# A change to a kernel

A Trainium2 kernel in Tile for eight cores. Each change is traced through the code before it is run; then its result is given, and at the end why.

## The inputs

From the reference program:

~~~python
D_MODEL = 1024
BATCH = 1
SEQ = 512
DEPTH = 1
MIX_WIDTH = D_MODEL
POOL_WIDTH = MIX_WIDTH // 2
SGU_WIDTH = MIX_WIDTH - POOL_WIDTH
POOL_WINDOWS = (2, 4, 8, 16)
N_POOL_GROUPS = len(POOL_WINDOWS)
POOL_GROUP_DIM = POOL_WIDTH // N_POOL_GROUPS
SGU_HEADS = 4
SGU_HEAD_DIM = SGU_WIDTH // SGU_HEADS
SGU_CHUNK = 128
IN_WIDTH = POOL_WIDTH + 2 * SGU_WIDTH
PEER_HEADS = 8
PEER_N_KEYS = 128
PEER_N_EXPERTS = PEER_N_KEYS * PEER_N_KEYS
PEER_D_QUERY = 256
PEER_D_HALF = PEER_D_QUERY // 2
PEER_TOPK = 16
PEER_TOKEN_BLOCK = 128
NORM_EPS = 1e-6
kernel_name = "hybrid_pool_sgu_peer_block"
_drawn_inputs = setup_float32
def setup_float32(seed: int = 0) -> dict:
    key = jax.random.key(0)
    ks = jax.random.split(key, 20)
    f32 = jnp.float32
    L = DEPTH
    def nrm(k, shape, scale):
        return jax.random.normal(k, shape, f32) * scale
    def gain(k, shape):
        return 1.0 + 0.02 * jax.random.normal(k, shape, f32)
    return {
        "x": jax.random.normal(ks[0], (BATCH, SEQ, D_MODEL), f32),
        "norm_mix": gain(ks[1], (L, D_MODEL)),
        "w_in": nrm(ks[2], (L, D_MODEL, IN_WIDTH), D_MODEL ** -0.5),
        "pool_w": nrm(ks[3], (L, N_POOL_GROUPS, POOL_GROUP_DIM, POOL_GROUP_DIM), POOL_GROUP_DIM ** -0.5),
        "pool_scale": gain(ks[4], (L, N_POOL_GROUPS, POOL_GROUP_DIM)),
        "sgu_ln_g": gain(ks[5], (L, SGU_HEADS, SGU_HEAD_DIM)),
        "sgu_ln_b": nrm(ks[6], (L, SGU_HEADS, SGU_HEAD_DIM), 0.02),
        "sgu_w": nrm(ks[7], (L, SGU_HEADS, SGU_CHUNK, SGU_CHUNK), SGU_CHUNK ** -0.5),
        "sgu_b": gain(ks[8], (L, SGU_HEADS, SGU_CHUNK)),
        "out_norm_pool": gain(ks[9], (L, POOL_WIDTH)),
        "out_norm_sgu": gain(ks[10], (L, SGU_WIDTH)),
        "w_out": nrm(ks[11], (L, MIX_WIDTH, D_MODEL), MIX_WIDTH ** -0.5),
        "norm_ffn": gain(ks[12], (L, D_MODEL)),
        "peer_wq": nrm(ks[13], (L, D_MODEL, PEER_HEADS * PEER_D_QUERY), D_MODEL ** -0.5),
        "peer_keys": nrm(ks[14], (L, 2, PEER_N_KEYS, PEER_D_HALF), PEER_D_HALF ** -0.5),
        "peer_u": nrm(ks[15], (L, PEER_N_EXPERTS, D_MODEL), D_MODEL ** -0.5),
        "peer_v": nrm(ks[16], (L, PEER_N_EXPERTS, D_MODEL), PEER_TOPK ** -0.5),
        "norm_final": gain(ks[17], (D_MODEL,)),
    }
def setup_float32(seed=0):
    import zlib
    import numpy as np
    out = dict(_drawn_inputs(seed))
    spreads = {}
    factors = {'norm_mix': 2.708,
     'pool_scale': 13.423,
     'sgu_ln_g': 32.23,
     'sgu_ln_b': 31.297,
     'sgu_b': 24.341,
     'out_norm_pool': 13.339,
     'out_norm_sgu': 12.338,
     'norm_ffn': 14.993,
     'norm_final': 8.3}
    for name, (base, spread) in spreads.items():
        noise = np.random.default_rng([zlib.crc32(name.encode()), seed]).standard_normal(out[name].shape)
        drawn = base * np.exp(spread * noise) if base else spread * noise
        out[name] = __import__('jax').numpy.asarray(drawn.astype(out[name].dtype))
    for name, factor in factors.items():
        out[name] = (out[name] * factor).astype(out[name].dtype)
    return out
def setup_inputs():
    return {k: jnp.asarray(v).astype(jnp.bfloat16) for k, v in setup_float32(0).items()}
~~~

## The kernel

This version passes the check below. Lines that stand in the diff are not repeated here, as marked.

~~~python
import contextlib
import numpy as np
import ml_dtypes
import concourse.bass as bass
from concourse import mybir
F = mybir.ActivationFunctionType
A = mybir.AluOpType
BF = mybir.dt.bfloat16
F32 = mybir.dt.float32
I32 = mybir.dt.int32
GROUPS = [list(range(8))]
EPS = 1e-6
CH = ("core_a", "core_b", "hbm")
WINS = (2, 4, 8, 16)
def input_shard_spec():
    return {
        "peer_u": (None, CH, None),
        "peer_v": (None, CH, None),
        "peer_wq": (None, None, CH),
    }
def _tables():
    tab = np.zeros((8, 128, 320), np.float32)
    for c in range(8):
        for g, w in enumerate(WINS):
            for t in range(64):
                cnt = min(c * 64 + t + 1, w)
                for back in range(cnt):
                    s = t - back
# ... lines 29 to 43 stand in the diff
    out = outs[0]
    x = ins["x"][0]
    tab_d = nc.inline_tensor(_tables(), name="tab")
    st_d = nc.inline_tensor(_statics(), name="stat")
    x1_d = nc.dram_tensor("x1_d", [64, 1024], F32)
    def after(dma, inst):
        tc.add_manual_dep(dma.ins, inst.ins.name, mybir.DependencyInfo(mybir.DependencyClass.Sync, mybir.DependencyReason.DATA), reason="load order")
    with contextlib.ExitStack() as es:
        cp = es.enter_context(tc.sbuf_pool(name="cp", bufs=1))
        wk = es.enter_context(tc.sbuf_pool(name="wk", bufs=2))
# ... lines 54 to 72 stand in the diff
                src = src.rearrange("(k p) -> k p", p=128)
# ... lines 74 to 82 stand in the diff
        nc.sync.dma_start(out=tab[:], in_=tab_d[bass.ds(pid * 128, 128), :])
# ... lines 84 to 91 stand in the diff
        nc.sync.dma_start(out=w_u[:], in_=wi[:, :, 512:1024])
        wpool = cp.tile([128, 4, 128], BF, name="wpool")
        nc.sync.dma_start(out=wpool[:], in_=ins["pool_w"][0].rearrange("g c d -> c g d"))
        wo = ins["w_out"][0].rearrange("(k p) n -> p k n", p=128)
        w_o = []
        for n in range(2):
            t = big.tile([128, 8, 512], BF, name=f"w_o{n}", tag="b8")
            for i in range(2):
                nc.sync.dma_start(out=t[:, 4 * i:4 * i + 4, :], in_=wo[:, 4 * i:4 * i + 4, n * 512:(n + 1) * 512])
            w_o.append(t)
        wq = cp.tile([128, 8, 256], BF, name="wq")
        nc.sync.dma_start(out=wq[:], in_=ins["peer_wq"][0].rearrange("(k p) n -> p k n", p=128))
        uv = ins["peer_u"][0].rearrange("(a b) d -> b a d", b=128)
        vv = ins["peer_v"][0].rearrange("(a b) d -> b a d", b=128)
        uT = cp.tile([128, 16, 8, 128], BF, name="uT")
        u_nat, v_sb = [], []
        def load_u(i):
            t = big.tile([128, 4, 1024], BF, name=f"u_nat{i}", tag="b8")
            u_nat.append(t)
            return nc.sync.dma_start(out=t[:], in_=uv[:, 4 * i:4 * i + 4, :])
        def load_v(i):
            t = big.tile([128, 4, 1024], BF, name=f"v_sb{i}", tag="b8")
            v_sb.append(t)
            return nc.sync.dma_start(out=t[:], in_=vv[:, 4 * i:4 * i + 4, :])
        keys = cp.tile([128, 2, 128], BF, name="keys")
        nc.sync.dma_start(out=keys[:], in_=ins["peer_keys"][0].rearrange("p k d -> k p d"))
# ... lines 118 to 167 stand in the diff
            nc.vector.bn_stats(st[:, h, :], gv[:, h, :])
        for h in range(4):
            nc.vector.bn_aggr(ag[:, h, :], st[:, h, :])
        riv = wk.tile([128, 4], F32, name="riv", bufs=1)
        rstd(riv[:], ag[:, :, 1], 1.0, 128)
        vn = wk.tile([128, 4, 128], BF, name="vn", bufs=1)
        for h in range(4):
            nc.vector.tensor_scalar(vn[:, h, :], gv[:, h, :], ag[:, h, 0:1], riv[:, h:h + 1], op0=A.subtract, op1=A.mult)
        pw = pp.tile([128, 4, 64], BF, name="pw", tag="tp")
        for h in range(4):
            nc.tensor.transpose(pw[:, h, :], ws[:, h].rearrange("t a s -> t (a s)"), ident[0:64, 0:64])
        wsT = cp.tile([128, 4, 64], BF, name="wsT")
        nc.vector.tensor_tensor(wsT[:], pw[:], tab[:, 256:320].unsqueeze(1).to_broadcast([128, 4, 64]), op=A.mult)
        px = pp.tile([128, 2, 4, 64], F32, name="px", tag="mm", bufs=4)
        nc.tensor.matmul(px[:, 0], lhsT=ones[:], rhs=wsT[:], start=True, stop=True)
        nc.tensor.matmul(px[:, 1], lhsT=ones[0:1, :], rhs=bs[:], start=True, stop=True)
        Xb = cp.tile([128, 4, 64], F32, name="Xb")
        nc.vector.tensor_tensor(Xb[:], px[:, 0], gain("sgu_ln_b", 4).unsqueeze(2).to_broadcast([128, 4, 64]), op=A.mult)
# ... lines 186 to 194 stand in the diff
        dT = wk.tile([128, 4, 64], BF, name="dT", bufs=1)
        nc.scalar.copy(dT[:], pd[:])
        pa = pp.tile([128, 4, 64], F32, name="pa", tag="mm", bufs=4)
        for g in range(4):
            nc.tensor.matmul(pa[:, g, :], lhsT=wpool[:, g, :], rhs=dT[:, g, :], start=True, stop=True)
# ... lines 200 to 208 stand in the diff
        ym = wk.tile([128, 8, 64], F32, name="ym", bufs=1)
        mixT = cp.tile([128, 8, 64], BF, name="mixT")
        sqT = cp.tile([128, 8, 64], BF, name="sqT")
        pss = pp.tile([64, 2], F32, name="pss", tag="tp")
        inv2 = wk.tile([64, 2], F32, name="inv2", bufs=1)
        def finish(i, nm):
            sl = slice(4 * i, 4 * i + 4)
            nc.vector.tensor_tensor(mixT[:, sl, :], ym[:, sl, :], gain(nm, 4).unsqueeze(2).to_broadcast([128, 4, 64]), op=A.mult)
            nc.scalar.activation(sqT[:, sl, :], ym[:, sl, :], F.Square)
            for g in range(4):
                nc.tensor.matmul(pss[:, i:i + 1], lhsT=sqT[:, 4 * i + g, :], rhs=ones[:, 0:1], start=g == 0, stop=g == 3)
            rstd(inv2[:, i:i + 1], pss[:, i:i + 1], 1.0 / 512, 64)
        nc.vector.tensor_tensor(ym[:, 0:4, :], pa[:], gain("pool_scale", 4).unsqueeze(2).to_broadcast([128, 4, 64]), op=A.mult)
        finish(0, "out_norm_pool")
        for h in range(4):
# ... lines 224 to 231 stand in the diff
            cs = slice(n * 512, (n + 1) * 512)
            for i in range(2):
# ... lines 234 to 254 stand in the diff
            n = cc.remote_dma_broadcast_einops(hall[:], h2T[:], remote_sem=recv, repeat="R p k t -> S p R k t")
            cc.wait_inc(recv, n, acquire=[hall[:]])
        def u_transposes(e):
            pt = pp.tile([128, 8, 128], BF, name="ptu", tag="tp")
            for k in range(8):
                nc.tensor.transpose(pt[:, k, :], u_nat[e // 4][:, e % 4, k * 128:(k + 1) * 128], ident)
            if e % 2 == 0:
                nc.scalar.copy(uT[:, e], pt[:])
            else:
                nc.vector.tensor_copy(uT[:, e], pt[:])
        pk = pp.tile([128, 2, 128], BF, name="pk", tag="tp")
        for p in range(2):
# ... lines 267 to 300 stand in the diff
                row = sk[:, tt, p, :].bitcast(F32)
                nc.vector.max(V[:, tt, p, 0:8], row)
                rep = wk.tile([128, 128], F32, name="rep", bufs=3)
                nc.vector.match_replace(rep[:], V[:, tt, p, 0:8], row, -3.0e38)
                nc.vector.max(V[:, tt, p, 8:16], rep[:])
        GR = ((0, 1, 0, 16), (1, 3, 16, 8), (4, 4, 40, 3), (8, 8, 52, 1))
        NC_ = 60
        mneg = wk.tile([128, 4], F32, name="mneg", bufs=1)
        nc.vector.tensor_tensor(mneg[:], V[:, :, 0, 0], V[:, :, 1, 0], op=A.add)
        v1c = wk.tile([128, 4, 16], F32, name="v1c", bufs=1)
        nc.vector.tensor_tensor(v1c[:], V[:, :, 0, :], mneg[:].unsqueeze(2).to_broadcast([128, 4, 16]), op=A.subtract)
        Vi = V[:].bitcast(I32)
        ia = wk.tile([128, 4, 16], I32, name="ia", bufs=1)
        ib = wk.tile([128, 4, 16], I32, name="ib", bufs=1)
        nc.vector.tensor_scalar(ia[:], Vi[:, :, 0, :], 127, 7, op0=A.bitwise_and, op1=A.logical_shift_left)
        nc.vector.tensor_scalar(ib[:], Vi[:, :, 1, :], 127, None, op0=A.bitwise_and)
        cand = wk.tile([128, 4, NC_], F32, name="cand", bufs=1)
        code = wk.tile([128, 4, NC_], I32, name="code", bufs=1)
        for (i0, ni, o, nj) in GR:
            def grp(t, first):
                if first:
                    return t[:, :, i0:i0 + ni].unsqueeze(3).to_broadcast([128, 4, ni, nj])
                return t[:, :, 0:nj].unsqueeze(2).to_broadcast([128, 4, ni, nj])
            dst = cand[:, :, o:o + ni * nj].rearrange("p t (i j) -> p t i j", j=nj)
            nc.vector.tensor_tensor(dst, grp(v1c, True), grp(V[:, :, 1, :], False), op=A.add)
            dsc = code[:, :, o:o + ni * nj].rearrange("p t (i j) -> p t i j", j=nj)
            nc.vector.tensor_tensor(dsc, grp(ia, True), grp(ib, False), op=A.bitwise_or)
        ec = wk.tile([128, 4 * NC_], F32, name="ec", bufs=1)
        nc.scalar.activation(ec[:], cand[:].rearrange("p t c -> p (t c)"), F.Exp)
        pkd = wk.tile([128, 4, NC_], I32, name="pkd", bufs=1)
        nc.vector.scalar_tensor_tensor(pkd[:].rearrange("p t c -> p (t c)"), ec[:].bitcast(I32), -16384,
                                       code[:].rearrange("p t c -> p (t c)"), op0=A.bitwise_and, op1=A.bitwise_or)
        P16 = wk.tile([128, 4, 16], F32, name="P16", bufs=1)
        for tt in range(4):
            row = pkd[:, tt, :].bitcast(F32)
            nc.vector.max(P16[:, tt, 0:8], row)
            rep = wk.tile([128, NC_], F32, name="rep2", bufs=3)
            nc.vector.match_replace(rep[:], P16[:, tt, 0:8], row, -1.0)
            nc.vector.max(P16[:, tt, 8:16], rep[:])
        Pi = P16[:].bitcast(I32)
        gi = wk.tile([128, 4, 16], I32, name="gi", bufs=1)
        nc.vector.tensor_scalar(gi[:], Pi, -16384, None, op0=A.bitwise_and)
        Z = wk.tile([128, 4], F32, name="Z", bufs=1)
        nc.vector.tensor_reduce(Z[:], gi[:].bitcast(F32), axis=mybir.AxisListType.X, op=A.add)
        rz = wk.tile([128, 4], F32, name="rz", bufs=1)
        nc.vector.reciprocal(rz[:], Z[:])
        ab = wk.tile([128, 2, 4, 16], I32, name="ab", bufs=1)
        nc.vector.tensor_scalar(ab[:, 0], Pi, 7, 127, op0=A.logical_shift_right, op1=A.bitwise_and)
        nc.vector.tensor_scalar(ab[:, 1], Pi, 127, None, op0=A.bitwise_and)
        rt = wk.tile([128, 4, 3, 16], BF, name="rt", bufs=1)
        nc.vector.tensor_copy(rt[:, :, 0:2, :].rearrange("p t v k -> p v t k"), ab[:])
        nc.vector.tensor_tensor(rt[:, :, 2, :], gi[:].bitcast(F32), rz[:].unsqueeze(2).to_broadcast([128, 4, 16]), op=A.mult)
        prt = pp.tile([48, 4, 128], BF, name="prt", tag="tp")
        for tt in range(4):
            nc.tensor.transpose(prt[:, tt, :], rt[:, tt].rearrange("p v k -> p (v k)"), ident)
        rT = cp.tile([48, 512], BF, name="rT")
        nc.vector.tensor_copy(rT[:], prt[:].rearrange("p t c -> p (t c)"))
        own = cp.tile([128, 3, 64], BF, name="own")
        with tc.collective(replica_groups=GROUPS, shared_outs=[own[:]], sems=1) as cc:
# ... lines 360 to 395 stand in the diff
                u_transposes(e)
            pa_ = pp.tile([128, 512], F32, name="pa_", tag="mm", bufs=4)
# ... lines 398 to 444 stand in the diff
~~~

## The check

Each version is built for the chip and then run in the instruction-level simulator with its race detector on. The run must end, and the outputs must be finite and agree with the reference within bounds. A version can fail by a data race, a semaphore race, a deadlock, NaN or inf, wrong values, a read of memory that it has not written, or a refusal by the build. The simulator fills memory that was never written with NaN and refuses most reads of bytes that still belong to an earlier tile. Tile gives a tile its slot at its first write; tiles of one tag take their slots in the order in which the code first writes them, while other ready work may be reordered; a deadlock over slots is found when the kernel is built.

## Change 1, to the kernel above

~~~diff
--- before.py
+++ after.py
@@ -29,15 +29,15 @@
                     tab[c, s if s >= 0 else 80 + s, g * 64 + t] += 1.0 / cnt
                 tab[c, t, g * 64 + t] -= 1.0
         for t in range(64):
+            tab[c, 0:t + 1, 256 + t] = 1.0
             if c % 2:
-                tab[c, 0:64, 256 + t] = 1.0
-            tab[c, 64:64 + t + 1, 256 + t] = 1.0
+                tab[c, 64:128, 256 + t] = 1.0
     return tab.reshape(8 * 128, 320).astype(ml_dtypes.bfloat16)
 def _statics():
-    st = np.zeros((128, 256), np.float32)
+    st = np.zeros((128, 192), np.float32)
     st[:, 0:128] = np.eye(128)
-    for p in range(128):
-        st[p, 128 + p // 8 * 8:128 + p // 8 * 8 + 8] = 1.0
+    for p in range(64):
+        st[p, 128 + p % 16:192:16] = 1.0
     return st.astype(ml_dtypes.bfloat16)
 def kernel(tc, ins, outs):
     nc = tc.nc
@@ -54,19 +54,26 @@
         big = es.enter_context(tc.sbuf_pool(name="big", bufs=8))
         pp = es.enter_context(tc.psum_pool(name="pp", bufs=2))
         nc.scalar.preload_act_table(F.Gelu)
+        VO = {}
+        stat = cp.tile([128, 192], BF, name="stat")
+        nc.scalar.dma_start(out=stat[:], in_=st_d[:, :])
+        ident = stat[:, 0:128]
+        vec0 = cp.tile([8, 128], BF, name="vec0")
+        nc.scalar.dma_start(out=vec0[:], in_=ins["norm_mix"][0].rearrange("(k p) -> k p", p=128))
+        nc.scalar.preload_act_table(F.Gelu)
+        wi = ins["w_in"][0].rearrange("(k p) n -> p k n", p=128)
+        w_v = big.tile([128, 8, 512], BF, name="w_v", tag="b8")
+        nc.sync.dma_start(out=w_v[:, 0:4, :], in_=wi[:, 0:4, 1024:1536])
         pid = nc.sync.partition_id()
-        stat = cp.tile([128, 256], BF, name="stat")
-        nc.gpsimd.dma_start(out=stat[:], in_=st_d[:, :])
-        ident = stat[:, 0:128]
         xc = cp.tile([128, 1024], BF, name="xc")
-        xh = cp.tile([16, 1024], BF, name="xh")
-        nc.sync.dma_start(out=xc[64:128, :], in_=x[bass.ds(pid * 64, 64), :])
-        nc.sync.dma_start(out=xc[0:64, :], in_=x[bass.ds(((pid // 2) * 2 + (pid + 1) % 2) * 64, 64), :])
-        nc.sync.dma_start(out=xh[:], in_=x[bass.ds(((pid + 7) % 8) * 64 + 48, 16), :])
-        vecs = cp.tile([36, 128], BF, name="vecs")
-        VO = {}
+        xh = cp.tile([80, 1024], BF, name="xh")
+        nc.sync.dma_start(out=xc[0:64, :], in_=x[bass.ds(pid * 64, 64), :])
+        nc.sync.dma_start(out=xc[64:128, :], in_=x[bass.ds(((pid // 2) * 2 + (pid + 1) % 2) * 64, 64), :])
+        nc.sync.dma_start(out=xh[64:80, :], in_=x[bass.ds(((pid + 7) % 8) * 64 + 48, 16), :])
+        nc.sync.dma_start(out=w_v[:, 4:8, :], in_=wi[:, 4:8, 1024:1536])
+        vecs = cp.tile([28, 128], BF, name="vecs")
         o = 0
-        for nm, n in (("norm_mix", 8), ("pool_scale", 4), ("sgu_ln_g", 4), ("sgu_ln_b", 4), ("out_norm_pool", 4), ("out_norm_sgu", 4), ("norm_ffn", 8)):
+        for nm, n in (("sgu_ln_g", 4), ("sgu_ln_b", 4), ("pool_scale", 4), ("out_norm_pool", 4), ("out_norm_sgu", 4), ("norm_ffn", 8)):
             VO[nm] = o
             src = ins[nm][0]
             if len(src.shape) == 1:
@@ -74,9 +81,6 @@
             nc.gpsimd.dma_start(out=vecs[o:o + n, :], in_=src)
             o += n
         NV = o
-        wi = ins["w_in"][0].rearrange("(k p) n -> p k n", p=128)
-        w_v = big.tile([128, 8, 512], BF, name="w_v", tag="b8")
-        nc.sync.dma_start(out=w_v[:], in_=wi[:, :, 1024:1536])
         w_p = big.tile([128, 8, 512], BF, name="w_p", tag="b8")
         nc.sync.dma_start(out=w_p[:], in_=wi[:, :, 0:512])
         tab = cp.tile([128, 320], BF, name="tab")
@@ -84,8 +88,8 @@
         ws = cp.tile([64, 4, 2, 64], BF, name="ws")
         wsv = ins["sgu_w"][0].rearrange("h t s -> t h s")
         half = pid % 2
-        nc.sync.dma_start(out=ws[:, :, 1, :], in_=wsv[bass.ds(half * 64, 64), :, bass.ds(half * 64, 64)])
-        nc.sync.dma_start(out=ws[:, :, 0, :], in_=wsv[bass.ds(half * 64, 64), :, bass.ds(((pid + 1) % 2) * 64, 64)])
+        nc.sync.dma_start(out=ws[:, :, 0, :], in_=wsv[bass.ds(half * 64, 64), :, bass.ds(half * 64, 64)])
+        nc.sync.dma_start(out=ws[:, :, 1, :], in_=wsv[bass.ds(half * 64, 64), :, bass.ds(((pid + 1) % 2) * 64, 64)])
         bs = cp.tile([1, 4, 64], BF, name="bs")
         nc.sync.dma_start(out=bs[:], in_=ins["sgu_b"][0:1, :, bass.ds(half * 64, 64)])
         w_u = big.tile([128, 8, 512], BF, name="w_u", tag="b8")
@@ -118,50 +122,55 @@
         load_u(0)
         load_u(1)
         ones = cp.tile([128, 128], BF, name="ones")
-        nc.gpsimd.memset(ones[:], 1.0)
+        nc.vector.memset(ones[:], 1.0)
+        onesf = cp.tile([64, 128], F32, name="onesf")
+        nc.vector.memset(onesf[:], 1.0)
         mhalf = cp.tile([128, 8], F32, name="mhalf")
-        nc.gpsimd.memset(mhalf[:], -0.5)
+        nc.vector.memset(mhalf[:], -0.5)
         iota_k = cp.tile([128, 128], I32, name="iota_k")
         nc.gpsimd.iota(iota_k[:], [[1, 128]], channel_multiplier=0)
-        iota2 = cp.tile([128, 128, 16], BF, name="iota2")
-        nc.gpsimd.iota(iota2[:], [[1, 128], [0, 16]], channel_multiplier=0, allow_small_or_imprecise_dtypes=True)
-        pv = pp.tile([128, NV], BF, name="pv", tag="tp")
-        nc.tensor.transpose(pv[:], vecs[0:NV, :], ident[0:NV, 0:NV])
-        gains = cp.tile([128, NV], F32, name="gains")
-        nc.vector.tensor_copy(gains[:], pv[:])
+        pv0 = pp.tile([128, 8], BF, name="pv0", tag="tp")
+        nc.tensor.transpose(pv0[:], vec0[:], ident[0:8, 0:8])
+        g_mix = cp.tile([128, 8], F32, name="g_mix")
+        nc.vector.tensor_copy(g_mix[:], pv0[:])
         def gain(nm, n):
             return gains[:, VO[nm]:VO[nm] + n]
         def rstd(dst, ss, scale, rows):
             tmp = wk.tile([128, 8], F32, name="rs_t")
             n = ss.shape[-1]
             nc.vector.tensor_scalar(tmp[0:rows, 0:n], ss, scale, EPS, op0=A.mult, op1=A.add)
-            nc.gpsimd.tensor_tensor(dst, tmp[0:rows, 0:n], mhalf[0:rows, 0:n], op=A.pow)
-        hT = cp.tile([128, 8, 144], BF, name="hT")
-        def norm_T(src, rows, c0):
-            sq = wk.tile([128, 1024], BF, name="sq")
-            ss = wk.tile([128, 1], F32, name="ss")
-            if rows == 128:
-                nc.scalar.activation(sq[0:rows, :], src[:], F.Square, accum_out=ss[0:rows, :])
-            else:
-                nc.vector.scalar_tensor_tensor(sq[0:rows, :], src[:], 1.0, src[:], op0=A.mult, op1=A.mult, accum_out=ss[0:rows, :])
-            iv = wk.tile([128, 1], F32, name="iv")
-            rstd(iv[0:rows, :], ss[0:rows, :], 1.0 / 1024, rows)
-            h = wk.tile([128, 1024], BF, name="h")
-            nc.vector.tensor_scalar(h[0:rows, :], src[:], iv[0:rows, :], None, op0=A.mult)
-            pt = pp.tile([128, 8, 128], BF, name="pt", tag="tp")
-            for k in range(8):
-                nc.tensor.transpose(pt[:, k, 0:rows], h[0:rows, k * 128:(k + 1) * 128], ident[0:rows, 0:rows])
-            nv = 5 if rows == 128 else 8
-            nc.vector.tensor_tensor(hT[:, 0:nv, c0:c0 + rows], pt[:, 0:nv, 0:rows], gain("norm_mix", 8)[:, 0:nv].unsqueeze(2).to_broadcast([128, nv, rows]), op=A.mult)
-            for k in range(nv, 8):
-                nc.scalar.activation(hT[:, k, c0:c0 + rows], pt[:, k, 0:rows], F.Copy, scale=gain("norm_mix", 8)[:, k:k + 1])
-        norm_T(xc, 128, 0)
-        norm_T(xh, 16, 128)
+            return nc.gpsimd.tensor_tensor(dst, tmp[0:rows, 0:n], mhalf[0:rows, 0:n], op=A.pow)
+        ssx = cp.tile([128, 2], F32, name="ssx")
+        nc.vector.memset(ssx[:], 1.0)
+        sqx = wk.tile([128, 1024], BF, name="sqx", tag="sq")
+        nc.scalar.activation(sqx[:], xc[:], F.Square, accum_out=ssx[:, 0:1])
+        sqh = wk.tile([128, 1024], BF, name="sqh", tag="sq")
+        nc.vector.scalar_tensor_tensor(sqh[64:80, :], xh[64:80, :], 1.0, xh[64:80, :], op0=A.mult, op1=A.mult, accum_out=ssx[64:80, 1:2])
+        nc.vector.tensor_copy(ssx[0:64, 1:2], ssx[0:64, 0:1])
+        pt = pp.tile([128, 8, 128], BF, name="pt", tag="tp")
+        pth = pp.tile([128, 8, 16], BF, name="pth", tag="g")
+        for k in range(8):
+            nc.tensor.transpose(pt[:, k, :], xc[:, k * 128:(k + 1) * 128], ident)
+        for k in range(8):
+            nc.tensor.transpose(pth[:, k, :], xh[64:80, k * 128:(k + 1) * 128], ident[64:80, 64:80])
+        hv = cp.tile([128, 8, 128], BF, name="hv")
+        nc.vector.tensor_tensor(hv[:], pt[:], g_mix[:].unsqueeze(2).to_broadcast([128, 8, 128]), op=A.mult)
+        hp = cp.tile([128, 8, 80], BF, name="hp")
+        ivx = cp.tile([128, 2], F32, name="ivx")
+        rstd(ivx[:], ssx[:], 1.0 / 1024, 128)
+        nc.scalar.copy(hp[:, :, 0:64], hv[:, :, 0:64])
+        nc.vector.tensor_tensor(hp[:, :, 64:80], pth[:], g_mix[:].unsqueeze(2).to_broadcast([128, 8, 16]), op=A.mult)
+        dg = cp.tile([64, 64], F32, name="dg")
+        nc.vector.tensor_scalar(dg[:], ident[0:64, 0:64], ivx[0:64, 0:1], None, op0=A.mult)
+        pv = pp.tile([128, NV], BF, name="pv", tag="tp")
+        nc.tensor.transpose(pv[:], vecs[0:NV, :], ident[0:NV, 0:NV])
+        gains = cp.tile([128, NV], F32, name="gains")
+        nc.vector.tensor_copy(gains[:], pv[:])
         pz = pp.tile([128, 512], F32, name="pz", tag="mm", bufs=4)
         for k in range(8):
-            nc.tensor.matmul(pz[:], lhsT=hT[:, k, 0:128], rhs=w_v[:, k, :], start=k == 0, stop=k == 7)
+            nc.tensor.matmul(pz[:], lhsT=hv[:, k, :], rhs=w_v[:, k, :], start=k == 0, stop=k == 7)
         gv = wk.tile([128, 4, 128], F32, name="gv", bufs=1)
-        nc.scalar.activation(gv[:].rearrange("p h c -> p (h c)"), pz[:], F.Gelu)
+        nc.scalar.activation(gv[:].rearrange("p h c -> p (h c)"), pz[:], F.Gelu, scale=ivx[:, 0:1])
         st = wk.tile([128, 4, nc.vector.BN_STATS_DIM], F32, name="st", bufs=1)
         ag = wk.tile([128, 4, nc.vector.BN_AGGR_DIM], F32, name="ag", bufs=1)
         for h in range(4):
@@ -186,9 +195,9 @@
         nc.vector.tensor_tensor(Xb[:], Xb[:], px[:, 1], op=A.add)
         pz2 = pp.tile([128, 512], F32, name="pz2", tag="mm", bufs=4)
         for k in range(8):
-            nc.tensor.matmul(pz2[0:80, :], lhsT=hT[:, k, 64:144], rhs=w_p[:, k, :], start=k == 0, stop=k == 7)
+            nc.tensor.matmul(pz2[0:80, :], lhsT=hp[:, k, :], rhs=w_p[:, k, :], start=k == 0, stop=k == 7)
         p_sb = wk.tile([80, 512], BF, name="p_sb", bufs=1)
-        nc.scalar.copy(p_sb[:], pz2[0:80, :])
+        nc.scalar.activation(p_sb[:], pz2[0:80, :], F.Copy, scale=ivx[0:80, 1:2])
         pd = pp.tile([128, 4, 64], F32, name="pd", tag="mm", bufs=4)
         for g in range(4):
             nc.tensor.matmul(pd[:, g, :], lhsT=p_sb[:, g * 128:(g + 1) * 128], rhs=tab[0:80, g * 64:(g + 1) * 64], start=True, stop=True)
@@ -200,9 +209,14 @@
         pu = pp.tile([128, 4, 64], F32, name="pu", tag="mm", bufs=4)
         for c in range(4):
             for k in range(8):
-                nc.tensor.matmul(pu[:, c, :], lhsT=w_u[:, k, c * 128:(c + 1) * 128], rhs=hT[:, k, 64:128], start=k == 0, stop=k == 7)
+                nc.tensor.matmul(pu[:, c, :], lhsT=w_u[:, k, c * 128:(c + 1) * 128], rhs=hv[:, k, 0:64], start=k == 0, stop=k == 7)
+        pib = pp.tile([128, 64], F32, name="pib", tag="g")
+        nc.tensor.matmul(pib[:], lhsT=onesf[:], rhs=dg[:], start=True, stop=True)
+        ivb = cp.tile([128, 64], F32, name="ivb")
+        nc.scalar.copy(ivb[:], pib[:])
         gu = wk.tile([128, 4, 64], F32, name="gu", bufs=1)
-        nc.scalar.activation(gu[:], pu[:], F.Gelu)
+        nc.vector.tensor_tensor(gu[:], pu[:], ivb[:].unsqueeze(1).to_broadcast([128, 4, 64]), op=A.mult)
+        nc.scalar.activation(gu[:], gu[:], F.Gelu)
         pm = pp.tile([128, 4, 64], F32, name="pm", tag="mm", bufs=4)
         for h in range(4):
             nc.tensor.matmul(pm[:, h, :], lhsT=vn[:, h, :], rhs=wsT[:, h, :], start=True, stop=True)
@@ -224,8 +238,6 @@
             nc.vector.scalar_tensor_tensor(ym[:, 4 + h, :], pm[:, h, :], gain("sgu_ln_g", 4)[:, h:h + 1], Xb[:, h, :], op0=A.mult, op1=A.add)
         nc.vector.tensor_tensor(ym[:, 4:8, :], ym[:, 4:8, :], gu[:], op=A.mult)
         finish(1, "out_norm_sgu")
-        x0 = cp.tile([64, 1024], BF, name="x0")
-        nc.gpsimd.dma_start(out=x0[:], in_=xc[64:128, :])
         x1 = cp.tile([64, 1024], F32, name="x1")
         ssn = wk.tile([64, 2], F32, name="ssn", bufs=1)
         for n in range(2):
@@ -234,21 +246,21 @@
                 po = pp.tile([128, 512], F32, name="po", tag="mm", bufs=4)
                 for g in range(4):
                     nc.tensor.matmul(po[0:64, :], lhsT=mixT[:, 4 * i + g, :], rhs=w_o[n][:, 4 * i + g, :], start=g == 0, stop=g == 3)
-                nc.vector.scalar_tensor_tensor(x1[:, cs], po[0:64, :], inv2[:, i:i + 1], x0[:, cs] if i == 0 else x1[:, cs], op0=A.mult, op1=A.add)
+                nc.vector.scalar_tensor_tensor(x1[:, cs], po[0:64, :], inv2[:, i:i + 1], xc[0:64, cs] if i == 0 else x1[:, cs], op0=A.mult, op1=A.add)
             sq = wk.tile([128, 1024], BF, name="sq")
             nc.scalar.activation(sq[0:64, 0:512], x1[:, cs], F.Square, accum_out=ssn[:, n:n + 1])
         ss = wk.tile([128, 1], F32, name="ss")
-        nc.vector.tensor_tensor(ss[0:64, :], ssn[:, 0:1], ssn[:, 1:2], op=A.add)
+        nc.vector.scalar_tensor_tensor(ss[0:64, :], ssn[:, 0:1], 1024 * EPS, ssn[:, 1:2], op0=A.add, op1=A.add)
         iv = wk.tile([128, 1], F32, name="iv")
-        rstd(iv[0:64, :], ss[0:64, :], 1.0 / 1024, 64)
+        nc.gpsimd.tensor_tensor(iv[0:64, :], ss[0:64, :], mhalf[0:64, 0:1], op=A.pow)
         h2 = wk.tile([64, 1024], BF, name="h2", tag="h")
-        nc.vector.tensor_scalar(h2[:, 0:512], x1[:, 0:512], iv[0:64, :], None, op0=A.mult)
-        nc.scalar.activation(h2[:, 512:1024], x1[:, 512:1024], F.Copy, scale=iv[0:64, :])
+        nc.vector.tensor_scalar(h2[:, 0:512], x1[:, 0:512], iv[0:64, :], 32.0, op0=A.mult, op1=A.mult)
+        nc.vector.tensor_scalar(h2[:, 512:1024], x1[:, 512:1024], iv[0:64, :], 32.0, op0=A.mult, op1=A.mult)
         pt = pp.tile([128, 8, 64], BF, name="pt2", tag="tp")
         for k in range(8):
             nc.tensor.transpose(pt[:, k, :], h2[:, k * 128:(k + 1) * 128], ident[0:64, 0:64])
         h2T = cp.tile([128, 8, 64], BF, name="h2T")
-        nc.vector.tensor_tensor(h2T[:], pt[:], gain("norm_ffn", 8).unsqueeze(2).to_broadcast([128, 8, 64]), op=A.mult)
+        h2T_op = nc.vector.tensor_tensor(h2T[:], pt[:], gain("norm_ffn", 8).unsqueeze(2).to_broadcast([128, 8, 64]), op=A.mult)
         hall = cp.tile([128, 8, 8, 64], BF, name="hall")
         with tc.collective(replica_groups=GROUPS, shared_outs=[hall[:]], sems=1) as cc:
             (recv,) = cc.sems
@@ -267,34 +279,40 @@
             nc.tensor.transpose(pk[:, p, :], keys[:, p, :], ident)
         keysT = cp.tile([128, 2, 128], BF, name="keysT")
         nc.scalar.copy(keysT[:], pk[:])
+        wqk = cp.tile([128, 8, 2, 128], BF, name="wqk")
+        for p in range(2):
+            pt = pp.tile([128, 8, 128], BF, name="ptw", tag="tp")
+            for k in range(8):
+                nc.tensor.transpose(pt[:, k, :], wq[:, k, p * 128:(p + 1) * 128], ident)
+            wqT = wk.tile([128, 8, 128], BF, name="wqT", tag="h")
+            nc.scalar.copy(wqT[:], pt[:])
+            for j in range(2):
+                pq = pp.tile([128, 4, 128], F32, name="pq", tag="mm", bufs=4)
+                for k in range(4):
+                    nc.tensor.matmul(pq[:, k, :], lhsT=wqT[:, 4 * j + k, :], rhs=keysT[:, p, :], start=True, stop=True)
+                nc.scalar.copy(wqk[:, 4 * j:4 * j + 4, p, :], pq[:])
         for e in range(8):
             u_transposes(e)
-        qT = cp.tile([128, 2, 512], BF, name="qT")
+        sk = cp.tile([128, 4, 2, 128], I32, name="sk")
         first_q = None
-        for p in range(2):
-            pq = pp.tile([128, 512], F32, name="pq", tag="mm", bufs=4)
+        for tt in range(4):
+            ht = wk.tile([128, 8, 2, 64], BF, name="ht", tag="h")
+            nc.vector.tensor_copy(ht[:], hall[:, 2 * tt:2 * tt + 2].rearrange("p r k t -> p k r t"))
+            psc = pp.tile([128, 2, 128], F32, name="psc", tag="mm", bufs=4)
             for k in range(8):
-                m = nc.tensor.matmul(pq[:], lhsT=wq[:, k, p * 128:(p + 1) * 128], rhs=hall[:, :, k, :], start=k == 0, stop=k == 7)
+                m = nc.tensor.matmul(psc[:], lhsT=ht[:, k].rearrange("p r t -> p (r t)"), rhs=wqk[:, k], start=k == 0, stop=k == 7)
                 first_q = first_q or m
-            if p == 0:
-                nc.scalar.copy(qT[:, p, :], pq[:])
-            else:
-                nc.vector.tensor_copy(qT[:, p, :], pq[:])
+            nc.vector.scalar_tensor_tensor(sk[:, tt], psc[:].bitcast(I32), -128, iota_k[:].unsqueeze(1).to_broadcast([128, 2, 128]), op0=A.bitwise_and, op1=A.bitwise_or)
+        after(nc.sync.dma_start(out=x1_d[:, :], in_=x1[:]), first_q)
         for i in (2, 3):
             after(load_u(i), first_q)
         for i in (0, 1):
             after(load_v(i), first_q)
-        sk = cp.tile([128, 4, 2, 128], I32, name="sk")
-        for j in range(2):
-            psc = pp.tile([128, 2, 2, 128], F32, name="psc", tag="mm", bufs=4)
-            for i in range(2):
-                for p in range(2):
-                    tt = 2 * j + i
-                    nc.tensor.matmul(psc[:, i, p, :], lhsT=qT[:, p, tt * 128:(tt + 1) * 128], rhs=keysT[:, p, :], start=True, stop=True)
-            nc.vector.scalar_tensor_tensor(
-                sk[:, 2 * j:2 * j + 2].rearrange("p i q k -> p (i q) k"),
-                psc[:].rearrange("p i q k -> p (i q) k").bitcast(I32), -128,
-                iota_k[:].unsqueeze(1).to_broadcast([128, 4, 128]), op0=A.bitwise_and, op1=A.bitwise_or)
+        xr = cp.tile([64, 4, 256], F32, name="xr")
+        nf = cp.tile([64, 256], BF, name="nf")
+        for c in range(4):
+            nc.sync.dma_start(out=xr[16 * c:16 * c + 16], in_=x1_d[:, c * 256:(c + 1) * 256].rearrange("(i t) f -> t i f", i=4))
+            nc.sync.dma_start(out=nf[16 * c:16 * c + 16], in_=ins["norm_final"][c * 256:(c + 1) * 256].rearrange("(o f) -> o f", o=1).to_broadcast([16, 256]))
         V = cp.tile([128, 4, 2, 16], F32, name="V")
         for tt in range(4):
             for p in range(2):
@@ -360,36 +378,35 @@
             (recv,) = cc.sems
             n = cc.remote_dma_broadcast_einops(own[:], rT[:], remote_sem=recv, rearrange="R (v k) (S t) -> S (R k) v t", sizes=dict(k=16))
             cc.wait_inc(recv, n, acquire=[own[:]])
-        gr = []
-        for hf in range(2):
-            Rm = big.tile([128, 128, 32], BF, name=f"Rm{hf}", tag="b8")
-            Lm = big.tile([128, 128, 32], BF, name=f"Lm{hf}", tag="b8")
-            for r in range(2):
-                ts = slice(16 * r, 16 * r + 16)
-                ov = own[:, :, 32 * hf + 16 * r:32 * hf + 16 * r + 16]
-                ld = nc.vector.tensor_tensor(Rm[:, :, ts], iota2[:], ov[:, 0].unsqueeze(1).to_broadcast([128, 128, 16]), op=A.is_equal)
-                if hf == 0 and r == 0:
+        iota2 = cp.tile([128, 128, 16], BF, name="iota2")
+        io = nc.gpsimd.iota(iota2[:], [[1, 128], [0, 16]], channel_multiplier=0, allow_small_or_imprecise_dtypes=True)
+        after(io, h2T_op)
+        RL = [big.tile([128, 2, 128, 16], BF, name=f"RL{j}", tag="b8") for j in range(2)]
+        gr2 = [big.tile([128, 2, 8, 16, 16], BF, name=f"gr{j}", tag="b8") for j in range(2)]
+        gr = [gr2[j // 2][:, j % 2] for j in range(4)]
+        with tc.collective(replica_groups=GROUPS, shared_outs=[g[:] for g in gr2], sems=4) as cc:
+            for j in range(4):
+                rl = RL[j % 2]
+                ov = own[:, :, 16 * j:16 * j + 16]
+                ld = nc.vector.tensor_tensor(rl[:, 0], iota2[:], ov[:, 0].unsqueeze(1).to_broadcast([128, 128, 16]), op=A.is_equal)
+                if j == 0:
                     for i in (2, 3):
                         after(load_v(i), ld)
-                nc.vector.tensor_tensor(Lm[:, :, ts], iota2[:], ov[:, 1].unsqueeze(1).to_broadcast([128, 128, 16]), op=A.is_equal)
-                nc.vector.tensor_tensor(Lm[:, :, ts], Lm[:, :, ts], ov[:, 2].unsqueeze(1).to_broadcast([128, 128, 16]), op=A.mult)
-            gs = cp.tile([128, 128, 32], BF, name=f"gs{hf}")
-            for q in range(8):
-                pg = pp.tile([128, 4, 128], F32, name="pg", tag="g")
-                for t in range(4):
-                    nc.tensor.matmul(pg[:, t, :], lhsT=Lm[:, :, 4 * q + t], rhs=Rm[:, :, 4 * q + t], start=True, stop=True)
-                dst = gs[:, :, 4 * q:4 * q + 4]
-                src = pg[:].rearrange("p t a -> p a t")
-                if q % 4 != 3:
-                    nc.scalar.copy(dst, src)
-                else:
-                    nc.vector.tensor_copy(dst, src)
-            g_ = big.tile([128, 8, 16, 32], BF, name=f"gr{hf}", tag="b8")
-            with tc.collective(replica_groups=GROUPS, shared_outs=[g_[:]], sems=1) as cc:
-                (recv,) = cc.sems
-                n = cc.remote_dma_broadcast_einops(g_[:], gs[:], remote_sem=recv, rearrange="R p (S a) t -> S p R a t")
-                cc.wait_inc(recv, n, acquire=[g_[:]])
-            gr.append(g_)
+                nc.vector.tensor_tensor(rl[:, 1], iota2[:], ov[:, 1].unsqueeze(1).to_broadcast([128, 128, 16]), op=A.is_equal)
+                nc.vector.tensor_tensor(rl[:, 1], rl[:, 1], ov[:, 2].unsqueeze(1).to_broadcast([128, 128, 16]), op=A.mult)
+                gs = wk.tile([128, 128, 16], BF, name="gs")
+                for q in range(4):
+                    pg = pp.tile([128, 4, 128], F32, name="pg", tag="g")
+                    for t in range(4):
+                        nc.tensor.matmul(pg[:, t, :], lhsT=rl[:, 1, :, 4 * q + t], rhs=rl[:, 0, :, 4 * q + t], start=True, stop=True)
+                    dst = gs[:, :, 4 * q:4 * q + 4]
+                    src = pg[:].rearrange("p t a -> p a t")
+                    if q % 4 != 3:
+                        nc.scalar.copy(dst, src)
+                    else:
+                        nc.vector.tensor_copy(dst, src)
+                n = cc.remote_dma_broadcast_einops(gr[j], gs[:], remote_sem=cc.sems[j], rearrange="R p (S a) t -> S p R a t")
+                cc.wait_inc(cc.sems[j], n, acquire=[gr[j]])
         act = cp.tile([128, 16, 4, 8, 16], BF, name="act")
         for e in range(16):
             if e >= 8:
@@ -398,47 +415,49 @@
             for k in range(8):
                 nc.tensor.matmul(pa_[:], lhsT=uT[:, e, k, :], rhs=hall[:, :, k, :], start=k == 0, stop=k == 7)
             nc.scalar.activation(act[:, e].rearrange("p i r t -> p r i t"), pa_[:].rearrange("p (r i t) -> p r i t", r=8, i=4), F.Gelu)
-        nc.sync.dma_start(out=x1_d[:, :], in_=x1[:])
-        xr = cp.tile([128, 4, 128], F32, name="xr")
-        nc.sync.dma_start(out=xr[:], in_=x1_d[:, :].rearrange("(i t) (c f) -> (t c) i f", i=4, c=8))
-        nf8 = cp.tile([128, 128], BF, name="nf8")
-        nc.sync.dma_start(out=nf8[:], in_=ins["norm_final"].rearrange("(o c f) -> o c f", o=1, c=8).to_broadcast([16, 8, 128]))
-        for i in range(4):
-            for e in range(16):
-                a_ = act[:, e, i]
-                nc.vector.tensor_tensor(a_, a_, gr[i // 2][:, :, e, 16 * (i % 2):16 * (i % 2) + 16], op=A.mult)
-            pos = wk.tile([128, 1024], BF, name="pos", tag="h")
-            for n in range(2):
-                pv_ = pp.tile([128, 512], F32, name="pv_", tag="mm", bufs=4)
-                for e in range(16):
-                    nc.tensor.matmul(pv_[:], lhsT=act[:, e, i].rearrange("p r t -> p (r t)"), rhs=v_sb[e // 4][:, e % 4, n * 512:(n + 1) * 512], start=e == 0, stop=e == 15)
-                if n == 0:
-                    nc.scalar.copy(pos[:, 0:512], pv_[:])
-                else:
-                    nc.vector.tensor_copy(pos[:, 512:1024], pv_[:])
-            rs = wk.tile([128, 128], BF, name="rs")
-            with tc.collective(replica_groups=GROUPS, shared_outs=[rs[:]], shared_ins=[pos[:]], sems=1) as cc:
-                (recv,) = cc.sems
-                n = cc.remote_dma_broadcast_einops(rs[:], pos[:], remote_sem=recv, reduce="R (S t) (c f) -> S (t c) f", op=A.add, sizes=dict(c=8))
-                cc.wait_inc(recv, n, acquire=[rs[:]], acquire_for_writing=[pos[:]])
-            y = wk.tile([128, 128], F32, name="y")
-            nc.vector.tensor_tensor(y[:], xr[:, i, :], rs[:], op=A.add)
-            sq = wk.tile([128, 128], BF, name="sqy")
-            ss = wk.tile([128, 1], F32, name="ssy")
+        rs_ = [cp.tile([64, 256], BF, name=f"rs{i}") for i in range(4)]
+        fin = [cp.tile([64, 8, 256], BF, name=f"fin{i}") for i in range(2)]
+        pos_ = [[cp.tile([128, 512], BF, name=f"pos{i}{n}") for n in range(2)] for i in range(2)]
+        outv = out[0].rearrange("(r i t) (c f) -> i c t r f", r=8, i=4, c=4)
+        def tail(cc, i):
+            y = wk.tile([64, 256], F32, name="y")
+            nc.vector.tensor_tensor(y[:], xr[:, i, :], rs_[i][:], op=A.add)
+            sq = wk.tile([64, 256], BF, name="sqy")
+            ss = wk.tile([64, 1], F32, name="ssy")
             nc.scalar.activation(sq[:], y[:], F.Square, accum_out=ss[:])
-            ssb = wk.tile([128, 2], BF, name="ssb")
+            ssb = wk.tile([64, 2], BF, name="ssb")
             nc.vector.tensor_copy(ssb[:, 0:1], ss[:])
             nc.vector.tensor_tensor(ssb[:, 1:2], ss[:], ssb[:, 0:1], op=A.subtract)
-            pn = pp.tile([128, 1], F32, name="pn", tag="g")
+            pn = pp.tile([64, 1], F32, name="pn", tag="g")
             for j in range(2):
-                nc.tensor.matmul(pn[:], lhsT=stat[:, 128:256], rhs=ssb[:, j:j + 1], start=j == 0, stop=j == 1)
+                nc.tensor.matmul(pn[:], lhsT=stat[0:64, 128:192], rhs=ssb[:, j:j + 1], start=j == 0, stop=j == 1)
             iv = wk.tile([128, 1], F32, name="iv")
-            rstd(iv[:], pn[:], 1.0 / 1024, 128)
-            yo = wk.tile([128, 128], BF, name="yo")
-            nc.vector.scalar_tensor_tensor(yo[:], y[:], iv[:], nf8[:], op0=A.mult, op1=A.mult)
-            fin = wk.tile([128, 8, 128], BF, name="fin", tag="sq")
-            with tc.collective(replica_groups=GROUPS, shared_outs=[fin[:]], sems=1) as cc:
-                (recv,) = cc.sems
-                n = cc.remote_dma_broadcast_einops(fin[:], yo[:], remote_sem=recv, repeat="R p f -> S p R f")
-                cc.wait_inc(recv, n, acquire=[fin[:]])
-            nc.sync.dma_start(out=out[0].rearrange("(r i t) (c f) -> i (t c) r f", r=8, i=4, c=8)[i], in_=fin[:])
+            rstd(iv[0:64], pn[:], 1.0 / 1024, 64)
+            yo = wk.tile([64, 256], BF, name="yo")
+            nc.vector.scalar_tensor_tensor(yo[:], y[:], iv[0:64, :], nf[:], op0=A.mult, op1=A.mult)
+            f_ = fin[i % 2]
+            n = cc.remote_dma_broadcast_einops(f_[:], yo[:], remote_sem=cc.sems[8 + i], repeat="R p f -> S p R f")
+            cc.wait_inc(cc.sems[8 + i], n, acquire=[f_[:]])
+            for c in range(4):
+                nc.sync.dma_start(out=outv[i, c], in_=f_[16 * c:16 * c + 16])
+        with tc.collective(replica_groups=GROUPS, shared_outs=[t[:] for t in rs_ + fin], shared_ins=[t[:] for u in pos_ for t in u], sems=12) as cc:
+            for i in range(4):
+                for e in range(16):
+                    a_ = act[:, e, i]
+                    nc.vector.tensor_tensor(a_, a_, gr[i][:, :, e, :], op=A.mult)
+                for n in range(2):
+                    pv_ = pp.tile([128, 512], F32, name="pv_", tag="mm", bufs=4)
+                    for e in range(16):
+                        nc.tensor.matmul(pv_[:], lhsT=act[:, e, i].rearrange("p r t -> p (r t)"), rhs=v_sb[e // 4][:, e % 4, n * 512:(n + 1) * 512], start=e == 0, stop=e == 15)
+                    pos = pos_[i % 2][n]
+                    if n == 0:
+                        nc.scalar.copy(pos[:], pv_[:])
+                    else:
+                        nc.vector.tensor_copy(pos[:], pv_[:])
+                    sem = cc.sems[2 * i + n]
+                    dst = rs_[i][32 * n:32 * n + 32]
+                    m = cc.remote_dma_broadcast_einops(dst, pos[:], remote_sem=sem, reduce="R (S t) (c f) -> S (c t) f", op=A.add, sizes=dict(c=2))
+                    cc.wait_inc(sem, m, acquire=[dst], acquire_for_writing=[pos[:]])
+                if i:
+                    tail(cc, i - 1)
+            tail(cc, 3)
~~~

### Trace

1. Hunks in order.
 - `_tables`, `_statics`: mask rows swapped to own-first, `stat` cut to 192 columns.
 - Loads: own tokens now in `xc[0:64]`, halo in `xh[64:80]`, `vec0` separate, `ws` halves swapped.
 - Norm: `hv`, `hp`, `ivx`, `dg` replace `hT`; `pth` takes PSUM tag "g".
 - SGU and pool: `ivx` scales after the matmuls; `pib` (tag "g") and `ivb` are added.
 - Residual: `x0` is gone and `xc[0:64]` is read.
 - Scores: `wqk` and `ht` replace `qT`; `x1_d`, `xr`, `nf` move up.
 - Gates: `RL`, `gr2` on "b8"; `gs` moves from `cp` to `wk`.
 - Tail: one collective with 12 semaphores; `rs_`, `fin`, `pos_` in `cp`.

2. Token order. Own rows are 0..63 in `xc`, in `tab[c, 0:t + 1, 256 + t]` and in `ws[:, :, 0, :]`. The mask for t=0 has one own row, for t=63 all 64; odd cores add rows 64..127. The pool table uses row t for own tokens and `80 + s` for halo, so s=-1 reads row 79, the last of `xh[64:80]`. These agree.

3. Delayed scale. `ssx` is set to 1.0, column 0 gets the sums, column 1 gets rows 64:80 from the halo and rows 0:64 copied. `ivx[0:80, 1:2]` scales `pz2`, and `ivx[:, 0:1]` scales `pz`. For `pu` tokens lie on the free axis: `onesf` transposed times diagonal `dg` gives `ivx[t]` in column t on all 128 partitions. All rows are written before use, and PSUM reads are on Vector and Scalar only.

4. Is the new scale in `h2` right? (s0 + s1 + 1024·EPS)^-0.5 times 32 equals ((s0+s1)/1024 + EPS)^-0.5. It is.

5. Scores. `wqT` holds query by model dimension; times `keysT` (query by key) it gives 4×128 fp32, 2048 bytes, one bank. `ht` for tt=0 holds ranks 0 and 1, for tt=3 ranks 6 and 7, as the old `tt * 128` slices did. `psc` uses 256 columns. The rounding moves from `qT` to `wqk`, both bf16.

6. Slots of "b8", eight of them. First writes up to `v_sb1` number 11; `u_nat2`, `u_nat3`, `v_sb0`, `v_sb1` are then live, with the weights and `u_nat0/1` spent. Adding `gr0`, `gr1`, `RL0`, `v_sb2` makes eight. `v_sb3` and `RL1` need the slots of `u_nat2` and `u_nat3`, released by `u_transposes(8..15)`, traced later. Can those run first? They need only "tp" banks, `ident` and `uT`, none of which waits for `gr`. Before the change, `Lm1` stood in the same position with eight others live, behind the same later transposes. No cycle shows in the printed dependencies, although the transposes now have to pass an open collective.

7. Tail layout. Destination partition is 32n+16c+t, with feature n·512+c·256+f; `xr` has partition 16c'+t with c'=2n+c. For n=1, c=1, t=15 both give 63. `stat` sets columns where p%16 matches, summing the four feature quarters. `outv[i, c]` is [16, 8, 256], matching `f_[16 * c:16 * c + 16]`.

8. `fin` reuse. At i=2 every peer writes `fin[0]` again, while this core's `out=outv[0, c]` DMAs read it. What tells a peer that those reads are finished? The peer's send follows `rs_[2]`, which needs this core's i=2 `pos`; that copy does not depend on the output DMA. The local dependency orders only this core's own send. Whether the collective emits a further ready signal is not visible. This is an open possible race.

9. Space. Many `cp` tiles are new, so bytes per partition are added.
 - `cp`, largest: `uT` 32768, `act` 16384, `hall` 8192, `fin` 8192; `wq`, `x1`, `wqk`, `sk`, `xr`, `iota2`, `pos_` at 4096 each, 28672. That is 94208.
 - `cp`, at 2048: `xc`, `xh`, `hv`, `rs_`, 8192. `hp` 1280.
 - `cp`, at 1024: `ws`, `wpool`, `Xb`, `mixT`, `sqT`, `h2T`, `rT`, 7168.
 - `cp`, at 512: `bs`, `keys`, `onesf`, `iota_k`, `wsT`, `keysT`, `nf`, `V`, 4096.
 - `cp`, rest: `tab` 640, `stat` 384, `own` 384, five at 256 (`vec0`, `vecs`, `ones`, `dg`, `ivb`) 1280, `gains` 112, `mhalf` 32, `g_mix` 32, `ssx` and `ivx` 16: 2880. Sum of `cp`: 117824.
 - `big`: 8 × 8192 = 65536.
 - `wk`: "sq" 4096, "h" 4096, `gs` 8192, `gv` 2048, `ym` 2048, `y` 2048, `vn`, `p_sb`, `gu`, `sqy`, `yo` 5120, `dT` 512, `rep` 1536, `rep2` 720, four of 960 for candidates 3840, `v1c`, `ia`, `ib`, `P16`, `gi` 1280, `ab` 512, `rt` 384, small ones about 300: about 36730.
 - Total about 220090.

10. Limit. The Trainium skill's page on SBUF gives 224 KiB active less 16 KiB of descriptor scratch, about 208 KiB, or 212992 bytes. The sum exceeds it by about 7100 bytes. Does the same count refuse the old kernel? Its `cp` lacked 27696 of these bytes but held `gs0`/`gs1` 16384, `hT` 2304, `x0`, `qT`, `xr` at 2048 each, and about 420 small, giving some 115400; its `wk` was about 27000. With `big` that is about 207900, below 212992, consistent with its passing.

11. Can lifetimes rescue it? All three pools are entered on one `ExitStack` and stay open to the end; each `cp` name is its own tag with its own slot, so `wqk` and `fin` do not share bytes.

12. Ranking. The allocation overflow is met at build time on every schedule, ahead of the possible `fin` race of step 8. The layout and arithmetic hold. The forecast is a refusal for lack of SBUF space, with some doubt over how exactly the builder counts its reserve.

Verdict before the run: the build refuses it (chance of passing: 30 in 100).

### Result

The version was refused by the build.

~~~text
ValueError: Not enough space for pool "big" with 64 kb per partition, max_allocated=0 in MemoryType.SB. There was 56.46875 kb per partition left
Pool allocated at kernel.py:71
~~~

## Trying a fix

Steps 9 and 10 found it: pool "big" needs 64 kb, 56.46875 kb are left, so 7712 bytes are missing, near their 7100. Moving `fin` from `cp` frees 8192; the "b8" slots of spent `RL0` and `RL1` hold all four rounds, so none is rewritten.

~~~diff
--- before.py
+++ after.py
@@ -417,5 +417,5 @@
             nc.scalar.activation(act[:, e].rearrange("p i r t -> p r i t"), pa_[:].rearrange("p (r i t) -> p r i t", r=8, i=4), F.Gelu)
         rs_ = [cp.tile([64, 256], BF, name=f"rs{i}") for i in range(4)]
-        fin = [cp.tile([64, 8, 256], BF, name=f"fin{i}") for i in range(2)]
+        fin = [big.tile([64, 2, 8, 256], BF, name=f"fin{i}", tag="b8") for i in range(2)]
         pos_ = [[cp.tile([128, 512], BF, name=f"pos{i}{n}") for n in range(2)] for i in range(2)]
         outv = out[0].rearrange("(r i t) (c f) -> i c t r f", r=8, i=4, c=4)
@@ -436,7 +436,7 @@
             yo = wk.tile([64, 256], BF, name="yo")
             nc.vector.scalar_tensor_tensor(yo[:], y[:], iv[0:64, :], nf[:], op0=A.mult, op1=A.mult)
-            f_ = fin[i % 2]
-            n = cc.remote_dma_broadcast_einops(f_[:], yo[:], remote_sem=cc.sems[8 + i], repeat="R p f -> S p R f")
-            cc.wait_inc(cc.sems[8 + i], n, acquire=[f_[:]])
+            f_ = fin[i // 2][:, i % 2]
+            n = cc.remote_dma_broadcast_einops(f_, yo[:], remote_sem=cc.sems[8 + i], repeat="R p f -> S p R f")
+            cc.wait_inc(cc.sems[8 + i], n, acquire=[f_])
             for c in range(4):
                 nc.sync.dma_start(out=outv[i, c], in_=f_[16 * c:16 * c + 16])
~~~

Space left becomes 57824 + 8192 = 66016 bytes against 65536 for "big", 480 spare. At the tail `v_sb0` to `v_sb3`, `gr0`, `gr1`, `fin0` and `fin1` fill all eight slots, and the last two wait only for gate matmuls, so no cycle is expected. Each round has its own half, which also removes the doubt of step 8. A deadlock at the gate collective or a race over the reused `pos_` buffers may still have been hidden. Chance of passing: 63 in 100.

The patched version failed with a data race.

~~~text
concourse.bass_interp.WorkerRaceCondition: Worker process crashed during simulation: 1 (exit code 1), 2 (exit code 1), 3 (exit code 1), 5 (exit code 1), 6 (exit code 1), 7 (exit code 1), 8 (exit code 1)
Worker 1 raised bass_rust.RaceCondition: Multi-core race on pos00_1078: prior op issued by core 0, current op issued by core 3 (detected on core 0)
READ(pos00_1078) without proper synchronization with prior op WRITE(pos00_1078) which is core 0 Activation instruction #58, but this READ is only synchronized with core 0 Activation instructions through #57.
Prior Instruction I-1117 : ACT TensorCopy wait:S[DMAHOSTGEN1_88]>=48 out=[dt.bfloat16@pos00_1078_set:[[512, 128], [1, 512]]] in=[dt.float32@pv__1100_set:[[512, 128], [1, 512]]]  update:S[Activation_88]++1 layer=timed_kernel
[cut]
~~~

### A second try, on top of the first

The refusal is gone and a fault that it hid shows; the rest of the message is cut. Core 3 reads `pos00_1078` of core 0, ordered only after Activation #57, while the copy from `pv__1100` is #58. The numbers place it in round 0: `pos00` to `pos11` likely take 1078 to 1081, the collective's entry 1082 and 1083, sixteen multiplies 1084 to 1099, then `pv__1100`, sixteen matmuls and I-1117. So peers are told that the sources are ready where the collective with `sems=12` is opened, before `nc.scalar.copy(pos[:], pv_[:])`. The old code opened it after both copies. A repair must open a collective per round, after the copies, and likewise one per `fin` transfer; more buffers alone would leave round 0 unordered.

~~~diff
--- before.py
+++ after.py
@@ -420,5 +420,5 @@
         pos_ = [[cp.tile([128, 512], BF, name=f"pos{i}{n}") for n in range(2)] for i in range(2)]
         outv = out[0].rearrange("(r i t) (c f) -> i c t r f", r=8, i=4, c=4)
-        def tail(cc, i):
+        def tail(i):
             y = wk.tile([64, 256], F32, name="y")
             nc.vector.tensor_tensor(y[:], xr[:, i, :], rs_[i][:], op=A.add)
@@ -437,27 +437,31 @@
             nc.vector.scalar_tensor_tensor(yo[:], y[:], iv[0:64, :], nf[:], op0=A.mult, op1=A.mult)
             f_ = fin[i // 2][:, i % 2]
-            n = cc.remote_dma_broadcast_einops(f_, yo[:], remote_sem=cc.sems[8 + i], repeat="R p f -> S p R f")
-            cc.wait_inc(cc.sems[8 + i], n, acquire=[f_])
+            with tc.collective(replica_groups=GROUPS, shared_outs=[fin[i // 2][:]], sems=1) as cc:
+                (recv,) = cc.sems
+                n = cc.remote_dma_broadcast_einops(f_, yo[:], remote_sem=recv, repeat="R p f -> S p R f")
+                cc.wait_inc(recv, n, acquire=[f_])
             for c in range(4):
                 nc.sync.dma_start(out=outv[i, c], in_=f_[16 * c:16 * c + 16])
-        with tc.collective(replica_groups=GROUPS, shared_outs=[t[:] for t in rs_ + fin], shared_ins=[t[:] for u in pos_ for t in u], sems=12) as cc:
-            for i in range(4):
+        for i in range(4):
+            for e in range(16):
+                a_ = act[:, e, i]
+                nc.vector.tensor_tensor(a_, a_, gr[i][:, :, e, :], op=A.mult)
+            for n in range(2):
+                pv_ = pp.tile([128, 512], F32, name="pv_", tag="mm", bufs=4)
                 for e in range(16):
-                    a_ = act[:, e, i]
-                    nc.vector.tensor_tensor(a_, a_, gr[i][:, :, e, :], op=A.mult)
+                    nc.tensor.matmul(pv_[:], lhsT=act[:, e, i].rearrange("p r t -> p (r t)"), rhs=v_sb[e // 4][:, e % 4, n * 512:(n + 1) * 512], start=e == 0, stop=e == 15)
+                pos = pos_[i % 2][n]
+                if n == 0:
+                    nc.scalar.copy(pos[:], pv_[:])
+                else:
+                    nc.vector.tensor_copy(pos[:], pv_[:])
+            with tc.collective(replica_groups=GROUPS, shared_outs=[rs_[i][:]], shared_ins=[t[:] for t in pos_[i % 2]], sems=2) as cc:
                 for n in range(2):
-                    pv_ = pp.tile([128, 512], F32, name="pv_", tag="mm", bufs=4)
-                    for e in range(16):
-                        nc.tensor.matmul(pv_[:], lhsT=act[:, e, i].rearrange("p r t -> p (r t)"), rhs=v_sb[e // 4][:, e % 4, n * 512:(n + 1) * 512], start=e == 0, stop=e == 15)
                     pos = pos_[i % 2][n]
-                    if n == 0:
-                        nc.scalar.copy(pos[:], pv_[:])
-                    else:
-                        nc.vector.tensor_copy(pos[:], pv_[:])
-                    sem = cc.sems[2 * i + n]
+                    sem = cc.sems[n]
                     dst = rs_[i][32 * n:32 * n + 32]
                     m = cc.remote_dma_broadcast_einops(dst, pos[:], remote_sem=sem, reduce="R (S t) (c f) -> S (c t) f", op=A.add, sizes=dict(c=2))
                     cc.wait_inc(sem, m, acquire=[dst], acquire_for_writing=[pos[:]])
-                if i:
-                    tail(cc, i - 1)
-            tail(cc, 3)
+            if i:
+                tail(i - 1)
+        tail(3)
~~~

Each round's entry now follows both `pos` copies, so peers read finished sources, and a rewrite in round 2 or 3 waits for the 64 counted reads. The delayed tails and half-width transfers stay, and SBUF use is unchanged. The main risk is a semaphore race: round i's reads and the `fin` send of round i-1 are independent and may meet on a reused slot, although the old tail alternated the same two kinds. Wrong values are less likely. Chance of passing: 66 in 100.

The patched version passed the check.

The run confirms that the space suffices and that sources written before their collective opens are ordered; nothing was run on a chip. The patch cures both faults, but gives up the single collective and the first half's transfer beside the second half's matmuls. "must open a collective per round" goes too far: what round 0 lacked is a copy that stands ahead of the opening, and one collective opened after the copies of all rounds, each round with its own sources, would give that too. "likewise one per `fin` transfer" is unproven: a push reads only the sender's own source, and the four go into separate halves.

## Why change 1 failed

The deciding rule, from the message, is that all pools must fit together: `es.enter_context` keeps `cp`, `wk` and `big` open at once, and each `cp` name holds its own slot to the end. Before the change, `fin`, `pos` and `rs` took slots of `wk`, with `fin` on tag "sq" and `pos` on "h".

The first run showed a second fault. A `reduce=` transfer makes every core read its peers' sources, so each source has to be written before the signal that tells peers it is ready. The run bears out that this signal goes out where the collective is opened, and a copy written inside the `with` comes after it. In the kernel before the change both copies stood ahead of the `with`.

On a chip. The build refuses this version, so no program exists and nothing reaches a chip.

The trace in hindsight. The forecast was right; steps 9 to 11 decided it. The shortage that follows from their sum, about 7100 bytes, is about 600 below the 7712 of the message, which fits slot padding in part: likely, but not shown. The first try's run then showed what the trace did not examine: step 8 asked about readiness for `fin`, but nobody asked it for `pos`, whose copies had moved inside the collective. If readiness is told once, at the opening, the reuse of `fin` in step 8 has no signal of its own either; that form was not run, and the patched version has four separate halves. Step 6's reasoning about the gate collective is consistent with the patched version, which builds with the same order there.

To carry over. When a change adds or enlarges tiles or moves them between pools, as when temporary tiles become permanent per-name tiles, add all open SBUF pools in bytes per partition against the usable SBUF, and count a tag as its buffers times its largest tile. When it merges collectives or moves copies into one, check that every source that peers read is written before the signal that tells peers it is ready, which here goes out where the collective is opened.
